# A change to a kernel

A Trainium2 kernel in raw Bass. Each change is traced through the code before it is run; then its result is given, and at the end why.

## The inputs

From the reference program:

~~~python
D_MODEL = 1024
BATCH = 1
SEQ = 256
DEPTH = 1
CHUNK = 64
Q_BLOCK = 128
SB_HEADS = 8
SB_HEAD_DIM = 64
SB_WIDTH = SB_HEADS * SB_HEAD_DIM
RW_HEADS = 8
RW_HEAD_DIM = 64
RW_WIDTH = RW_HEADS * RW_HEAD_DIM
W_LORA = 64
A_LORA = 64
G_LORA = 128
GN_EPS = RW_HEAD_DIM * 1e-5
N_BRANCH = 2
SB_COLS = 3 * SB_WIDTH
RW_COLS = 3 * RW_WIDTH + W_LORA + A_LORA + G_LORA
GATE_COLS = N_BRANCH * D_MODEL
IN_COLS = SB_COLS + RW_COLS + GATE_COLS
D_FF = ((8 * D_MODEL + 3 * 256 - 1) // (3 * 256)) * 256
RMS_EPS = 1e-6
D_MIX = D_MODEL
POOL_WIDTH = D_MIX // 4
POOL_WINDOWS = (2, 4, 8, 16)
N_POOL_GROUPS = len(POOL_WINDOWS)
POOL_GROUP_DIM = POOL_WIDTH // N_POOL_GROUPS
SSD_WIDTH = D_MIX - POOL_WIDTH
SSD_HEAD_DIM = 64
SSD_HEADS = SSD_WIDTH // SSD_HEAD_DIM
SSD_GROUPS = 4
SSD_HEADS_PER_GROUP = SSD_HEADS // SSD_GROUPS
SSD_STATE = 128
SSD_CONV = 4
SSD_CHUNK = 128
SSD_CONV_DIM = SSD_WIDTH + 2 * SSD_GROUPS * SSD_STATE
N_EXPERT_GROUPS = 4
EXPERTS_PER_GROUP = 8
TOP_K = 2
def setup_inputs(seed=0):
    out = dict(first_inputs(seed))
    for name, value in second_inputs(seed + 1).items():
        if name != "x":
            out[name + "_2"] = value
    return out
def setup_inputs(seed=0):
    import zlib
    import numpy as np
    out = dict(_drawn_inputs(seed))
    spreads = {}
    factors = {'lnx_b': 3.911, 'conv_b_2': 3.17, 'b_group_2': 8.0, 'b_router_2': 4.998, 'd_skip_2': 3.068}
    for name, (base, spread) in spreads.items():
        noise = np.random.default_rng([zlib.crc32(name.encode()), seed]).standard_normal(out[name].shape)
        drawn = base * np.exp(spread * noise) if base else spread * noise
        out[name] = __import__('jax').numpy.asarray(drawn.astype(out[name].dtype))
    for name, factor in factors.items():
        out[name] = (out[name] * factor).astype(out[name].dtype)
    return out
~~~

## The kernel

This version passes the check below. Parts that the changes do not touch are left out, as marked.

~~~python
import numpy as np
import concourse.bass as bass
from concourse import mybir
from contextlib import ExitStack
F32 = mybir.dt.float32
F32R = mybir.dt.float32r
U8 = mybir.dt.uint8
I32 = mybir.dt.int32
ALU = mybir.AluOpType
ACT = mybir.ActivationFunctionType
AX = mybir.AxisListType
P = 128
SEQ = 256
NT = SEQ // P
D = 1024
# ... lines 16 to 26 left out
EPS = 1e-6
# ... lines 28 to 39 left out
EF = 512
KE = EF // P
# ... lines 42 to 57 left out
CONST, NCONST = const_layout()
# ... lines 59 to 127 left out
    for mm in RW_ORDER:
# ... lines 129 to 135 left out
    for mm in range(2):
# ... lines 137 to 228 left out
        for name, w, first, last in buffers:
# ... lines 230 to 245 left out
def build(nc, A, out):
    BANK = plan_banks()
    ctx = ExitStack()
    with ctx:
        sems = {}
        def S(name):
            if name not in sems:
                sems[name] = ctx.enter_context(nc.semaphore(name))
            return sems[name]
        start = {}
        def sb(name, shape, dt=F32):
            start[name] = -(-nc.sbuf_base // 32) * 32
            return ctx.enter_context(nc.sbuf_tensor(name, shape, dt))
        def rounded(name, shape, buffer, words=0):
            return nc.alloc_sbuf_tensor_at(name, [P] + shape, F32R, offset=start[buffer] + 4 * words)
        con = sb("con", [P, NCONST])
        lvl = sb("lvl", [P, 2 * LEVELS * P], U8)
        parcol = sb("parcol", [P, PARBLOCK[-1]])
        xres = sb("xres", [P, NT, D])
# ... lines 265 to 271 left out
        bank = [ctx.enter_context(nc.psum_tensor(f"bank{b}", [P, 512], F32)) for b in range(8)]
# ... lines 273 to 287 left out
        ss, ms, sd, rstd = ([tiny(4) for _ in range(7)] for _ in range(4))
# ... lines 289 to 291 left out
        gss, gms, spare, b_perm, slot_gate = tiny(8), tiny(8), tiny(3), tiny(16), tiny(1)
# ... lines 293 to 303 left out
        g1, g2, wua, gup, npost, fpost, fin = (B(n) for n in ("g1", "g2", "wua", "gup", "npost", "fpost", "fin"))
# ... lines 305 to 318 left out
        hi, hi_rw = ([rounded(f"{b}_high{n}", [SLOT], "arena", where[f"{b}{n}"][0]) for n in range(3)] for b in ("hi", "hrw"))
        fh, fT_lo = (rounded(n, [KF, SEQ], "arena", where[b][0]) for n, b in (("f_high", "fh"), ("f_low", "fT")))
        hT_hi = {n: rounded(f"h{n}_high", [KD, SEQ], "arena", where[f"hh{n}"][0]) for n in (0, 1, 2, 3)}
        hT0_lo, hT3_lo = (rounded(f"h{n}_low", [KD, SEQ], "arena", where[f"hl{n}"][0]) for n in (0, 3))
        osb_hi, osb_lo, orw_hi, orw_lo = (rounded(n, [PAIRS, SEQ], "arena", where[b][0]) for n, b in (
            ("osb_high", "osbh"), ("osb_low", "osb"), ("orw_high", "orwh"), ("orw_low", "orw")))
        hT_lo, ring_lo = rounded("h_low", [KD, SEQ], "hT"), rounded("ring_low", [RING, SLOT], "ring")
        merged_hi = rounded("merged_high", [KD, SEQ], "arena", where["mgh"][0])
        merged_lo = [rounded(f"merged_low{n}", [4, SEQ], "arena", where[f"gates{n}"][0]) for n in range(2)]
# ... lines 328 to 333 left out
        ys, ysq, mixT, gtmp = B("ys", NT), B("ysq", NT), B("mixT", KD), B("gtmp")
        ew = B("ew", 3)
        sa, ac, acT = B("sa", NT), B("ac", NT), B("acT", NT, KE)
        lg, gate, rs = B("lg", NT), B("gate", NT), B("rs")
        posq, gateq, onew, square_out = B("posq"), B("gateq"), B("onew", NT, 2), B("xh")[:, 0:D]
        hg = hT
# ... lines 340 to 346 stand in the diff
            if turn:
                pe.wait_ge(bank_free[b], turn)
            return bank[b]
        def full(key):
            return bank_full[BANK[key][0]], 1
        def filled(eng, key):
            b, turn = BANK[key]
            eng.wait_ge(bank_full[b], turn + 1)
            return bank[b]
# ... lines 356 to 369 left out
        for c, last in enumerate((("qk", 1), ("qk", 3), ("v", 1))):
# ... lines 371 to 379 left out
        stream("sb_out", [(0, cols(A["w_sb_out"][0], 0, D))], ("sem", "sb_used", 1))
# ... lines 381 to 398 left out
        for n, (key, parts, last) in enumerate(W):
# ... lines 400 to 445 left out
        out_tok = out[0].rearrange("(i p) d -> p i d", p=P)
        block = ctx.enter_context(nc.Block())
        @block.sync
        def _(sp):
            sp.dma_start(xres[:, :, :], x_tok).then_inc(S("x_in"), 16)
            def parameters(t):
                a = 0
                for name, r in PAR[t]:
                    src = A[name].rearrange("x y z -> (x y z)") if len(A[name].shape) == 3 else \
                        A[name].rearrange("x y -> (x y)")
                    sp.dma_start(parrow[a:a + r, t, :], src.rearrange("(r c) -> r c", c=P)).then_inc(S(f"par_in{t}"), 16)
                    a += r
            parameters(0)
            sp.dma_start(con[:, 0:P], A["consts"][:, 0:P]).then_inc(S("ident_in"), 16)
            freed_by = {}
            def bcast(dst, src, n):
                return sp.dma_start(dst, src.partition_broadcast(P)).then_inc(S(n), 16)
            for n, (key, parts, last) in enumerate(W):
                r = n % RING
                if n == 2:
                    sp.dma_start(con[:, P:NCONST], A["consts"][:, P:NCONST]).then_inc(S("con_in"), 16)
                    for t in range(1, NPAR):
                        parameters(t)
                if n == 3:
                    sp.dma_start(wua[0:64, :], A["w_up"][0]).then_inc(S("small_in"), 16)
                    sp.dma_start(wua[64:128, :], A["a_up"][0]).then_inc(S("small_in"), 16)
                    sp.dma_start(gup[:, :], A["g_up"][0]).then_inc(S("small_in"), 16)
                    sp.dma_start(B("lvlf"), A["levels"]).then_inc(S("lvl_in"), 16)
# ... lines 474 to 478 left out
                if key == ("ada", 3):
                    bcast(dtb, A["dt_bias_2"][0], "router_in")
                    sp.dma_start(wgr[:, :, 0:EG], A["w_group_2"][0].rearrange("(p k) c -> p k c", p=P)).then_inc(S("router_in"), 16)
                    sp.dma_start(wgr[:, :, EG:36], A["w_router_2"][0].rearrange("(p k) c -> p k c", p=P)).then_inc(S("router_in"), 16)
# ... lines 483 to 488 left out
                for c0, src in parts:
                    k, w = src.shape[1], src.shape[2]
                    dst = ring[:, r, c0:c0 + k * w].rearrange("p (k c) -> p k c", k=k)
                    sp.dma_start(dst, src).then_inc(slot_full[r], 16)
# ... lines 493 to 503 left out
            sp.wait_ge(S("gms"), NT)
            drained(sp, ("pm",))
            for x in (1, 0):
                if x == 0:
                    for r in range(RING):
                        filled(sp, freed_by[r])
                for c in range(KD // 2):
                    load_w13(0, c, x)
                for c in range(KE // 2):
                    load_w2(0, 0, c, x)
            sp.wait_ge(S("xn"), 8)
            for c in range(KE // 2):
                for x in range(2):
                    load_w2(1, 1, c, x)
            def next_w13(p):
                for c in range(KD // 2):
                    sp.wait_ge(S("w13_used"), p * 4 + (c + 1))
                    for x in range(2):
                        load_w13(p + 1, c, x)
            def next_w2(p, q, used):
                for c in range(KE // 2):
                    sp.wait_ge(S("w2_used"), used + (c + 1))
                    for x in range(2):
                        load_w2(p + 2, q, c, x)
            with sp.Fori(0, EP // 2 - 2) as it:
                for q in range(2):
                    next_w13(it * 2 + q)
                    next_w2(it * 2 + q, q, it * 4 + 2 * q)
            next_w13(EP - 4)
            next_w2(EP - 4, 0, 2 * (EP - 4))
            next_w13(EP - 3)
# ... lines 535 to 543 stand in the diff
            ident = K("ident")
            def keep_busy(ps, n):
                for _ in range(n):
                    mm(ps[:, 0:512], ident, con[:, 0:512], start=True, stop=True)
            def norm_transposes(s):
                for kk in range(4):
                    ps = write(pe, ("hT", s, kk))
                    if kk == 0:
                        keep_busy(ps, (0, 7, 10, 4)[s])
                    for k2 in range(2):
                        for i in range(NT):
# ... lines 555 to 557 left out
                            last = nc.tensor.transpose(ps[:, (k2 * NT + i) * P:(k2 * NT + i + 1) * P],
                                                       xn[s][:, i, k * P:(k + 1) * P], ident)
# ... lines 560 to 609 left out
            def to_columns(t):
# ... lines 611 to 613 left out
                nc.tensor.transpose(ps[:, 0:rows], parrow[0:rows, t, :], ident[0:rows, 0:rows]).then_inc(*full(("par", t)))
# ... lines 615 to 740 left out
            for j in range(2):
                gate_ps = write(pe, ("ga", j))
                for h in range(4 * j, 4 * j + 4):
# ... lines 744 to 755 left out
                    mm(ps[:, SEQ:SEQ + P], K("neg_suffix"), rz[:, h, SEQ:SEQ + P], start=False, stop=True,
                       skip_group_check=True).then_inc(*full(("l", h)))
# ... lines 758 to 760 left out
            for p in range(PAIRS):
# ... lines 762 to 765 left out
                for h in range(2):
                    d = DH * h
                    n = 2 * p + h
                    mm(ps[d:d + DH, 0:SEQ], vtok[:, 0, n * DH:(n + 1) * DH], az[:, n, 0:SEQ], start=True, stop=False,
                       skip_group_check=True)
# ... lines 771 to 991 left out
            for g in range(GRP):
                o, c0 = 64 * (g % 2), SEQ * (g // 2)
                mm(ps[o:o + 64, c0:c0 + SEQ], u[:, 0, g * 64:(g + 1) * 64], band[:, g, 0:SEQ], start=(g < 2), stop=False,
                   skip_group_check=True)
# ... lines 996 to 1083 left out
            keep_busy(ps, 5)
# ... lines 1085 to 1092 left out
                uses = max(t for bb, t in BANK.values() if bb == b) + 1
                pe.wait_ge(bank_free[b], uses)
            def clear_sums():
                pe.wait_ge(S("zero"), 1)
# ... lines 1097 to 1102 stand in the diff
                    for i in range(NT):
                        for x in (x_hi, x_lo):
                            last = mm(b[:, (k % 2) * SEQ:(k % 2 + 1) * SEQ], x[:, i, k * P:(k + 1) * P], one[:, i, :],
                                      start=(i == 0 and x is x_hi), stop=(i == NT - 1 and x is x_lo))
                    if k % 2:
                        last.then_inc(S("gathered"), 1)
            def both(b, x):
                return bank[b][x * CAP:(x + 1) * CAP, 0:512]
            def hidden(p, q, quads):
                pe.wait_ge(S("hg"), quads * 4)
                if not isinstance(p, int) or p > 0:
                    pe.wait_ge(S("ac_turned"), p)
                    pe.wait_ge(S("w_turned"), p)
# ... lines 1116 to 1123 left out
            def turn_ac(p):
                pe.wait_ge(S("ac"), p + 1)
                for f in range(KE):
                    last = nc.tensor.transpose(bank[6][:, f * P:(f + 1) * P], ac[:, 0, f * P:(f + 1) * P], ident)
                last.then_inc(S("turns"), 1)
            def turn_weights(q, quads):
                pe.wait_ge(S("onew"), quads)
                for i in range(NT):
                    last = nc.tensor.transpose(bank[7][:, i * P:(i + 1) * P], onew[:, i, q, :], ident)
                last.then_inc(S("w_turns"), 1)
            def expert_out(p, q, turn):
# ... lines 1135 to 1148 stand in the diff
                        for y in (y_hi[n], y_lo[:, n, :]):
                            last = mm(bank[2 * i + n][:, 0:512], oneT[:, i * P:(i + 1) * P], y, start=False, stop=False,
                                      skip_group_check=True)
                    if isinstance(p, int) and p == EP - 1:
                        last.then_inc(S("summed"), 1)
            keep_busy(bank[4], 5)
            pe.wait_ge(S("crowded"), 1)
            many = pe.value_load(crowded[0:1, 0:1])
            with pe.If(many > 0):
                clear_sums()
                with pe.Fori(0, EP // 2) as two:
                    for q in range(2):
# ... lines 1161 to 1163 left out
                        for x in range(2):
                            for i in range(NT):
                                for half in range(2):
                                    for k in range(KD):
                                        last = mm(bank[4 + 2 * i + half][:, 0:512], hT[:, k, i * P:(i + 1) * P],
                                                  w13s[x][:, k, half * EF:(half + 1) * EF], start=(k == 0), stop=(k == KD - 1))
                                    last.then_inc(S("hidden"), 1)
                            for i in range(NT):
                                pe.wait_ge(S("act_out"), it * 4 + (2 * x + i + 1))
                                for f in range(KE):
                                    last = nc.tensor.transpose(bank[4 + 2 * i][:, f * P:(f + 1) * P],
                                                               ac[:, i, f * P:(f + 1) * P], ident)
                                last.then_inc(S("turns"), 1)
                            for c in range(KE // 2):
                                pe.wait_ge(w2_full[q][c], two * 32 + 32)
                            for i in range(NT):
                                pe.wait_ge(S("turned"), it * 4 + (2 * x + i + 1))
                                for n in range(2):
                                    for f in range(KE):
                                        last = mm(bank[2 * i + n][:, 0:512], acT[:, i, f, :],
                                                  w2s[q][x][f // 2][:, f % 2, n * 512:(n + 1) * 512],
                                                  start=False, stop=False, skip_group_check=True)
                                if x == 1:
                                    last.then_inc(*((S("w13_used"), 4) if i == 0 else (S("w2_used"), 2)))
            with pe.Else():
                pe.wait_ge(S("x_split"), NT)
                pe.wait_ge(S("one"), 1)
# ... lines 1191 to 1197 stand in the diff
                with pe.Fori(0, EP // 2 - 1) as it:
                    p = it * 2 + 1
                    hidden(p, 1, it + 1)
                    pe.wait_ge(S("one"), it + 2)
                    pe.wait_ge(S("y_slots"), p * 2)
# ... lines 1203 to 1215 left out
                    expert_out(p, 0, it + 1)
                hidden(EP - 1, 1, EP // 2)
                combine(EP - 2)
# ... lines 1219 to 1224 stand in the diff
            A_ = nc.scalar.activation
            def bcast(dst, src, n):
                return act.dma_start(dst, src.partition_broadcast(P)).then_inc(S(n), 16)
            squares = [0]
            def next_square():
                if squares[0]:
                    act.wait_ge(S("sq"), squares[0])
                squares[0] += 1
            def pre_norm(n, ready, dump):
                for i in range(NT):
                    ready(i)
                    next_square()
                    A_(dump, xres[:, i, :], ACT.Square, accum_out=ss[n][:, i:i + 1]).then_inc(S("sq"), 1)
            def root(n):
                act.wait_ge(S("ms"), n + 1)
                A_(sd[n][:, 0:NT], ms[n][:, 0:NT], ACT.Sqrt).then_inc(S("sd"), 1)
            def load_root(n):
                act.wait_ge(S("sd"), 1)
                A_(spare[:, n:n + 1], sd[0][:, 0:1], ACT.Sqrt)
            def transposed(s, scale, bias):
                for kk in (0, 2):
                    ps = filled(act, ("hT", s, kk))
                    for k2 in range(2):
                        k = 2 * kk + k2
                        kw = {"bias": bias(k)} if bias else {}
                        ins = A_(hT[:, k, :], ps[:, k2 * SEQ:(k2 + 1) * SEQ], ACT.Identity, scale=scale(k), **kw)
                    ins.then_inc(*free(("hT", s, kk)))
            def post_norm(n, name):
                for j in range(4):
# ... lines 1254 to 1256 left out
                    A_(junk[:, 0:512], ps[:, :], ACT.Square, accum_out=ss[n][:, 2 * i + half:2 * i + half + 1]
                       ).then_inc(S("sq"), 1)
                root(n)
            def high_parts(n):
# ... lines 1261 to 1264 left out
                for a in range(2):
                    f = slice(a * words // 2, (a + 1) * words // 2)
                    A_(high_of(n)[:, f], ring[:, r, f], ACT.Copy).then_inc(S("high"), 1)
# ... lines 1268 to 1275 left out
            pre_norm(0, lambda i: act.wait_ge(S("x_in"), 16), junk)
# ... lines 1277 to 1281 left out
            A_(hT_hi[0][:, :, :], hT[:, :, :], ACT.Copy).then_inc(S("h0_high"), 1)
# ... lines 1283 to 1290 left out
            for j in RW_ORDER:
# ... lines 1292 to 1302 left out
                elif j == 3:
# ... lines 1304 to 1310 left out
                    for jj in range(2):
                        ps = filled(act, ("lg", jj))
                        A_(gT[:, 2 * jj:2 * jj + 2, :].rearrange("p a b -> p (a b)"), ps[:, :], ACT.Copy).then_inc(*free(("lg", jj)))
                    act.wait_ge(S("kk_raw"), 1)
                    A_(tmp, kkT, ACT.Square).then_inc(S("kk_sq"), 1)
                elif j == 0:
                    ps = filled(act, ("kn",))
                    A_(nmr[0:HEADS, :], ps[0:HEADS, 0:SEQ], ACT.Sqrt).then_inc(*free(("kn",)))
# ... lines 1319 to 1321 left out
            A_(aT, cum, ACT.Exp, scale=DECAY).then_inc(S("e_inc"), 1)
            A_(lw, lw, ACT.Exp, scale=DECAY).then_inc(S("e_exc"), 1)
            A_(tmp, cum, ACT.Exp, scale=-DECAY).then_inc(S("e_inv"), 1)
            A_(pc, total, ACT.Exp, scale=DECAY).then_inc(S("pc"), 1)
# ... lines 1326 to 1330 left out
            A_(cum, cum, ACT.Exp, scale=DECAY).then_inc(S("e_suf"), 1)
# ... lines 1332 to 1343 left out
            def to_tokens(i):
                ps = filled(act, ("tok", i, 0))
                A_(zb[:, i, :, DH:P], ps[:, :].rearrange("p (h d) -> p h d", h=HEADS), ACT.Copy).then_inc(*free(("tok", i, 0)))
                ps = filled(act, ("tok", i, 1))
                A_(btok[:, i, :], ps[:, :], ACT.Copy).then_inc(*free(("tok", i, 1)))
# ... lines 1349 to 1358 left out
            def ada_rows(c):
# ... lines 1360 to 1363 left out
                A_(dst, src, ACT.Copy).then_inc(*free(("ad", c)))
            for p in range(PAIRS):
# ... lines 1366 to 1368 left out
                A_(osb[:, p, :], ps[:, 0:SEQ], ACT.Copy).then_inc(*free(("o", p)))
            c = 1
            for i in range(NT):
# ... lines 1372 to 1385 left out
                for q in range(2):
# ... lines 1387 to 1389 left out
                    A_(tk[:, 4 * q:4 * q + 4, :], v[:, :, DH:P], ACT.Copy).then_inc(*free(("u", i, q)))
                ps = filled(act, ("y", i))
                A_(yT[:, :, i * P:(i + 1) * P], ps[:, :].rearrange("p (h t) -> p h t", h=4), ACT.Copy).then_inc(*free(("y", i)))
            for j in range(2):
                drained(act, ("m", j))
            A_(tmp, yT, ACT.Square).then_inc(S("y_sq"), 1)
            A_(hT_hi[3][:, :, :], hT[:, :, :], ACT.Copy).then_inc(S("h3_high"), 1)
# ... lines 1397 to 1400 left out
            A_(osb_hi[:, :, :], osb, ACT.Copy).then_inc(S("osb_high"), 1)
# ... lines 1402 to 1404 left out
            A_(nmr[0:HEADS, :], nmr[0:HEADS, :], ACT.Sqrt).then_inc(S("y_sd"), 1)
# ... lines 1406 to 1411 left out
            A_(orw_hi[:, :, :], orw, ACT.Copy).then_inc(S("orw_high"), 1)
# ... lines 1413 to 1415 left out
            for dm in range(KD):
                act.wait_ge(S("merged"), dm + 1)
                A_(merged_hi[:, dm, :], gates[dm], ACT.Copy).then_inc(S("merged_high"), 1)
# ... lines 1419 to 1422 left out
            pre_norm(2, lambda i: act.wait_ge(S("x_new"), i + 1), junk)
# ... lines 1424 to 1428 left out
            for f in range(KF):
# ... lines 1430 to 1433 left out
                if f % 2:
                    drained(act, ("ff", f - 1))
                    drained(act, ("ff", f))
                    A_(fh[:, f - 1:f + 1, :], fT[:, f - 1:f + 1, :], ACT.Copy).then_inc(S("f_high"), 1)
# ... lines 1438 to 1442 left out
            pre_norm(4, lambda i: act.wait_ge(S("x_new"), 2 + i + 1), junk)
# ... lines 1444 to 1478 left out
            A_(dtmp, dtmp, ACT.Exp, scale=-1.0).then_inc(S("dt_e"), 1)
# ... lines 1480 to 1492 left out
            for i in range(NT):
                for a in range(2):
                    ps = filled(act, ("xt", i, a))
                    w = 512 if a == 0 else 256
                    A_(xtok[:, i, 512 * a:512 * a + w], ps[:, 0:w], ACT.Copy).then_inc(*free(("xt", i, a)))
            ps = filled(act, ("bt",))
            A_(btk, ps[:, :], ACT.Copy).then_inc(*free(("bt",)))
            for a in range(2):
                ps = filled(act, ("cst", a))
                A_(st[:, 384 * a:384 * a + 384], ps[:, 0:384], ACT.Copy).then_inc(*free(("cst", a)))
            for i in range(NT):
                act.wait_ge(S("gms"), i + 1)
                A_(gms[:, GRP * i:GRP * i + GRP], gms[:, GRP * i:GRP * i + GRP], ACT.Sqrt).then_inc(S("gsd"), 1)
                for a in range(2):
                    ps = filled(act, ("mt", i, a))
                    for c in range(4 if a == 0 else 2):
                        m = 4 * a + c
                        ins = A_(mixT[:, 2 + m, i * P:(i + 1) * P], ps[:, c * P:(c + 1) * P], ACT.Copy,
                                 scale=par("ssd_norm_w_2", m))
                    ins.then_inc(*free(("mt", i, a)))
            pre_norm(5, lambda i: act.wait_ge(S("x_new"), 4 + i + 1), junk)
            root(5)
            transposed(3, lambda k: modc[:, 32 + k:33 + k], lambda k: modc[:, 24 + k:25 + k])
            for i in range(NT):
                act.wait_ge(S("xn"), 6 + i + 1)
                A_(x_hi[:, i, :], xn[3][:, i, :], ACT.Copy).then_inc(S("x_high"), 1)
# ... lines 1519 to 1525 left out
            with act.If(many > 0):
                with act.Fori(0, EP) as it:
                    for x in range(2):
                        for i in range(NT):
                            act.wait_ge(S("hidden"), it * 8 + (4 * x + 2 * i + 2))
                            A_(sa[:, i, :], bank[4 + 2 * i][:, :], ACT.Silu).then_inc(S("sa"), 1)
                        for i in range(NT):
                            act.wait_ge(S("turns"), it * 4 + (2 * x + i + 1))
                            A_(acT[:, i, :, :], bank[4 + 2 * i][:, :].rearrange("p (f t) -> p f t", f=KE), ACT.Copy
                               ).then_inc(S("turned"), 1)
            with act.Else():
                def gathered(t, half, b):
                    act.wait_ge(S("gathered"), t * 4 + (2 * half + 1))
                    for k2 in range(2):
                        k = 4 * half + k2
                        ins = A_(hg[:, k, :], bank[b][:, k2 * SEQ:(k2 + 1) * SEQ], ACT.Identity, bias=modc[:, 24 + k:25 + k],
                                 scale=modc[:, 32 + k:33 + k])
                    ins.then_inc(S("hg"), 1)
                def silu(p):
                    act.wait_ge(S("w13_used"), p * 4 + 4)
                    A_(sa[:, 0, :], bank[6][:, :], ACT.Silu).then_inc(S("sa"), 1)
                def turned(p):
# ... lines 1548 to 1557 stand in the diff
                    slots_out(p)
                gathered(0, 0, 4)
                gathered(0, 1, 6)
                pair(0)
                with act.Fori(0, EP // 2 - 1) as it:
                    p = it * 2 + 1
                    silu(p)
                    gathered(it + 1, 0, 4)
                    turned(p)
                    gathered(it + 1, 1, 4)
                    slots_out(p)
# ... lines 1569 to 1576 stand in the diff
                _, words = split_words(n)
                pool.wait_ge(S("high"), 2 * n + 2)
                low_part(nc.gpsimd, n, 0, words).then_inc(S("in2_low"), 1)
            pool.wait_ge(S("csil"), 1)
# ... lines 1581 to 1585 left out
            for half in range(2):
                pool.wait_ge(S("att_ln"), half + 1)
                hs = slice(4 * half, 4 * half + 4)
# ... lines 1589 to 1594 left out
            eye = K("ident").unsqueeze(1).to_broadcast([P, HEADS, P])
# ... lines 1596 to 1603 left out
            for c in range(KF // 2):
                pool.wait_ge(S("f_high"), c + 1)
                f = slice(2 * c, 2 * c + 2)
                nc.gpsimd.tensor_tensor(fT_lo[:, f, :], fT[:, f, :], fh[:, f, :].bitcast(F32), ALU.subtract).then_inc(S("f_low"), 1)
# ... lines 1608 to 1610 left out
        def _(dve):
            V = nc.vector
            steps = [0]
            def link(ins):
                steps[0] += 1
                ins.then_inc(S("dve_step"), 1)
                dve.wait_ge(S("dve_step"), steps[0])
            def cast(ap, *shape):
                return ap.to_broadcast(list(shape))
            sq_seen = [0]
            def inverse_root(n, halves):
                sq_seen[0] += NT * halves
                dve.wait_ge(S("sq"), sq_seen[0])
                src = ss[n][:, 0:NT]
                if halves == 2:
                    v = ss[n].rearrange("p (i h) -> p i h", h=2)
                    link(V.tensor_tensor(ms[n][:, 0:NT], v[:, :, 0], v[:, :, 1], ALU.add))
                    src = ms[n][:, 0:NT]
                V.tensor_scalar(ms[n][:, 0:NT], src, 1.0 / D, EPS, ALU.mult, ALU.add).then_inc(S("ms"), 1)
                dve.wait_ge(S("sd"), n + 1)
                link(V.reciprocal(rstd[n][:, 0:NT], sd[n][:, 0:NT]))
            def pre_norm(n, s, spread=False):
                inverse_root(n, 1)
                for i in range(NT):
                    dst, src = xn[s][:, i, :], xres[:, i, :]
                    if spread:
                        dst, src = dst.rearrange("t (k p) -> t k p", k=KD), src.rearrange("t (p k) -> t k p", k=KD)
                    V.tensor_scalar(dst, src, rstd[n][:, i:i + 1], None, ALU.mult).then_inc(S("xn"), 1)
# ... lines 1639 to 1647 left out
            def transposed_low(s, scale, bias):
                for kk in range(4):
# ... lines 1650 to 1653 left out
                    for k2 in range(2):
# ... lines 1655 to 1658 left out
                        else:
                            ins = V.scalar_tensor_tensor(hT_lo[:, k, :], cols, scale(k), hT_hi[s][:, k, :].bitcast(F32), ALU.mult, ALU.subtract)
                    if bias:
                        link(ins)
                        ins = V.tensor_tensor(hT_lo[:, two, :], hT[:, two, :], hT_hi[s][:, two, :].bitcast(F32), ALU.subtract)
# ... lines 1664 to 1670 left out
            def post_norm(n, name, buf, weight):
                for j in range(4):
                    half, i = (j // 2, j % 2) if name == "mo" else (j % 2, j // 2)
                    ps = filled(dve, (name, i, half))
                    dve.wait_ge(S("sq"), sq_seen[0] + j + 1)
# ... lines 1676 to 1679 left out
                for i in range(NT):
                    V.scalar_tensor_tensor(xres[:, i, :], buf[:, i, :], rstd[n][:, i:i + 1], xres[:, i, :], ALU.mult, ALU.add
                                           ).then_inc(S("x_new"), 1)
# ... lines 1683 to 1693 left out
            V.tensor_tensor(hT0_lo[:, :, :], hT[:, :, :], hT_hi[0][:, :, :].bitcast(F32), ALU.subtract).then_inc(S("h0_low"), 1)
# ... lines 1695 to 1701 left out
            for n, j in enumerate(RW_ORDER):
                ps = filled(dve, ("rw", j))
                dve.wait_ge(S("rw_own"), n + 1)
                for h in range(2):
                    m = 2 * j + h
                    dst = shifted(m)[:, 1:SEQ]
                    ins = V.scalar_tensor_tensor(dst, ps[:, h * SEQ:(h + 1) * SEQ - 1], par("mu_rw", m), dst, ALU.mult, ALU.add)
# ... lines 1709 to 1734 left out
                elif j == 0:
                    drained(dve, ("kn",))
                    link(V.tensor_scalar(nmr[0:HEADS, :], nmr[0:HEADS, :], 1e-12, None, ALU.max))
                    V.reciprocal(nmr[0:HEADS, :], nmr[0:HEADS, :]).then_inc(S("kk_inv"), 1)
# ... lines 1739 to 1752 left out
            V.tensor_tensor(lw, cum, lw, ALU.subtract).then_inc(S("ex"), 1)
            for j in (0, 1):
                drained(dve, ("rw", j))
            for m in range(4):
                ins = V.scalar_tensor_tensor(bon[:, m, :], rT[:, m, :], par("r_k", m), kT[:, m, :], ALU.mult, ALU.mult)
# ... lines 1758 to 1767 left out
            V.tensor_tensor(ch, cast(tot.unsqueeze(3), P, 4, 4, CH), ch, ALU.subtract).then_inc(S("to_end"), 1)
# ... lines 1769 to 1813 left out
            for i in range(NT):
                for h in range(HEADS):
                    ps = filled(dve, ("g", i, h))
                    V.tensor_tensor(gm[:, h, :], ps[:, :], K("gram_mask"), ALU.mult).then_inc(*free(("g", i, h)))
# ... lines 1818 to 1847 left out
                for p in range(PAIRS):
                    ins = V.scalar_tensor_tensor(phi[:, k - 1, p, :], K("ident"), pc[:, 4 * p + k:4 * p + k + 1],
# ... lines 1850 to 1860 left out
            for j in range(2):
                ps = filled(dve, ("m", j))
                V.tensor_tensor(yT[:, 2 * j:2 * j + 2, :], yT[:, 2 * j:2 * j + 2, :],
                                ps[:, :].rearrange("p (a b) -> p a b", a=2), ALU.subtract).then_inc(*free(("m", j)))
            dve.wait_ge(S("h3_high"), 1)
            V.tensor_tensor(hT3_lo[:, :, :], hT[:, :, :], hT_hi[3][:, :, :].bitcast(F32), ALU.subtract).then_inc(S("h3_low"), 1)
# ... lines 1867 to 1869 left out
            V.tensor_tensor(osb_lo[:, :, :], osb, osb_hi[:, :, :].bitcast(F32), ALU.subtract).then_inc(S("osb_low"), 1)
# ... lines 1871 to 1873 left out
            V.reciprocal(nmr[0:HEADS, :], nmr[0:HEADS, :]).then_inc(S("y_inv"), 1)
# ... lines 1875 to 1890 left out
            V.tensor_tensor(orw_lo[:, :, :], orw, orw_hi[:, :, :].bitcast(F32), ALU.subtract).then_inc(S("orw_low"), 1)
# ... lines 1892 to 1911 left out
            for i in range(NT):
                dve.wait_ge(S("x_new"), i + 1)
# ... lines 1914 to 1927 left out
            dve.wait_ge(S("x_new"), 4)
# ... lines 1929 to 1931 left out
            for j in range(7):
                drained(dve, ("xb", j))
                for d in range(1, 4):
                    for h in range(2):
                        m = 2 * j + h
                        ins = V.scalar_tensor_tensor(xs[:, m, d:SEQ], xraw[:, m, 0:SEQ - d], par("conv_w_2", (3 - d) * MX + m),
# ... lines 1938 to 1993 left out
            def gated_norm(i):
# ... lines 1995 to 1998 left out
                V.tensor_scalar(gms[:, g], gss[:, g], 1.0 / GW, EPS, ALU.mult, ALU.add).then_inc(S("gms"), 1)
# ... lines 2000 to 2017 left out
            for i in range(NT):
                for n in range(2):
                    f = slice(512 * n, 512 * n + 512)
                    ps = filled(dve, ("mx", i, n))
                    V.tensor_tensor(gtmp, ps[:, :], g1[:, f], ALU.mult).then_inc(*free(("mx", i, n)))
                    drained(dve, ("mx", i, n))
                    ins = V.tensor_tensor(xres[:, i, f], xres[:, i, f], gtmp, ALU.add)
                    if n == 1:
                        ins.then_inc(S("x_new"), 1)
                        dve.wait_ge(S("x_new"), 5 + i)
                    else:
                        link(ins)
            dve.wait_ge(S("x_new"), 6)
# ... lines 2031 to 2033 left out
            V.memset(rs[0:1, 0:1], 0.0).then_inc(S("zero"), 1)
            for kk in range(4):
                drained(dve, ("hT", 3, kk))
            for i in range(NT):
                dve.wait_ge(S("x_high"), i + 1)
                V.tensor_tensor(x_lo[:, i, :], xn[3][:, i, :], x_hi[:, i, :].bitcast(F32), ALU.subtract).then_inc(S("x_split"), 1)
# ... lines 2040 to 2057 left out
            V.tensor_tensor(ex_g, lg[:, :, 0:EG], cast(best_g.unsqueeze(2), P, NT, EG), ALU.subtract).then_inc(S("g_shift"), 1)
# ... lines 2059 to 2068 left out
            V.tensor_tensor(rtb[1][:, 0:NT], v2, v1, ALU.subtract).then_inc(S("v_gap"), 1)
# ... lines 2070 to 2085 left out
            for i in range(NT):
                link(V.tensor_copy(by_pair(gateq)[:, i], pairs(gate)[:, i]))
            ps = filled(dve, ("rk",))
            ranks = ps[:, 0:NT * EXPERTS].rearrange("p (i c) -> p i c", i=NT)
            for i in range(NT):
                link(V.scalar_tensor_tensor(by_pair(posq)[:, i], pairs(ranks)[:, i], 1.0, pairs(sel)[:, i], ALU.add, ALU.mult))
# ... lines 2092 to 2097 left out
            def in_rows(x):
                return x.rearrange("s (q f) -> s q f", f=KE)
            def by_row(x):
                return x.rearrange("s (f q) -> s q f", f=KE)
            with dve.If(many > 0):
                with dve.Fori(0, EP) as it:
                    for x in range(2):
                        for i in range(NT):
                            dve.wait_ge(S("sa"), it * 4 + (2 * x + i + 1))
# ... lines 2107 to 2113 stand in the diff
                    return buf[:, bass.ds(t * 8, 8)].unsqueeze(2).to_broadcast([P, 4 * NT, CAP])
                def by_slot(x):
                    return x.rearrange("p (y s) -> p y s", s=CAP)
                one_flat = by_slot(one[:, :, :].rearrange("p i c -> p (i c)"))
# ... lines 2118 to 2128 left out
                def gathered(t, half, b):
                    dve.wait_ge(S("gathered"), t * 4 + (2 * half + 2))
                    for k2 in range(2):
                        k = 4 * half + 2 + k2
                        ins = V.tensor_scalar(hg[:, k, :], bank[b][:, k2 * SEQ:(k2 + 1) * SEQ], modc[:, 32 + k:33 + k],
                                              modc[:, 24 + k:25 + k], ALU.mult, ALU.add)
                    ins.then_inc(S("hg"), 1)
                def activate(p):
                    dve.wait_ge(S("sa"), p + 1)
                    V.tensor_tensor(by_row(ac[:, 0, :]), in_rows(sa[:, 0, :]), in_rows(bank[7][:, :]), ALU.mult).then_inc(S("ac"), 1)
                def weights_turned(p):
                    dve.wait_ge(S("w_turns"), p + 1)
# ... lines 2141 to 2150 stand in the diff
                    slots_out(p)
                choose(0)
                gathered(0, 0, 5)
# ... lines 2154 to 2168 left out
                gathered(EP // 2 - 1, 1, 5)
                weights_turned(EP - 3)
                weigh(EP // 2 - 1)
# ... lines 2172 to 2193 stand in the diff
        'conv_b_2', 'dt_bias_2', 'a_log_2', 'd_skip_2', 'ssd_norm_w_2', 'w_out_2', 'w_group_2', 'b_group_2',
        'w_router_2', 'b_router_2', 'w13_2', 'w2_2', 'final_norm_w_2']
def kernel(**inputs):
# ... lines 2197 to 2210 left out
    out = nc.dram_tensor("out", (1, SEQ, D), _mybir.dt.from_np(_np.dtype("float32")), kind="ExternalOutput").ap()
# ... lines 2212 to 2214 left out
~~~

## The check

Each version is built for the chip and then run in the instruction-level simulator with its race detector on. The run must end, and the outputs must be finite and agree with the reference within bounds. A version can fail by a data race, a semaphore race, a deadlock, NaN or inf, wrong values, a read of memory that it has not written, or a refusal by the build. The simulator fills memory that was never written with NaN and refuses most reads of bytes that still belong to an earlier tile.

## Change 1, to the kernel above

~~~diff
--- before.py
+++ after.py
@@ -340,7 +340,9 @@
         one, oneT = rounded("one_r", [NT, 2 * P], "arena", where["one"][0]), rounded("one_turned", [SEQ], "arena", where["oneT"][0])
         x_hi, x_lo = (rounded(n, [NT, D], "arena", where[b][0]) for n, b in (("x_high", "xh"), ("x_low", "xn3")))
         y_hi = [rounded(f"y_high{n}", [512], "arena", where[b][0] + EF)[:, :] for n, b in enumerate(("sa", "ac"))]
-        y_lo = rounded("y_low", [2, 512], "con", CONST["gram_mask"][0])
+        a = CONST["gram_mask"][0]
+        y_out = con[:, a:a + D].rearrange("p (n c) -> p n c", n=2)
+        y_lo = rounded("y_low", [2, 512], "con", a)
         rtb = [B("rt", 8)[:, n] for n in range(8)]
         def write(pe, key):
             b, turn = BANK[key]
@@ -535,9 +537,11 @@
             next_w13(EP - 2)
             next_w2(EP - 3, 1, 2 * (EP - 3))
             for i in range(NT):
-                sp.wait_ge(S("y_out"), i + 1)
-                sp.dma_start(out_tok[:, i, :], xres[:, i, :]).then_inc(S("stored"), 16)
-            sp.wait_ge(S("stored"), 16 * NT)
+                for n in range(2):
+                    if (i, n) != (1, 1):
+                        sp.wait_ge(S("y_out"), 2 * i + n + 1)
+                        sp.dma_start(out_tok[:, i, n * 512:(n + 1) * 512], xres[:, i, n * 512:(n + 1) * 512]).then_inc(S("stored"), 16)
+            sp.wait_ge(S("stored"), 16 * 2 * NT)
         @block.tensor
         def _(pe):
             mm = nc.tensor.matmul
@@ -1097,6 +1101,12 @@
                 for b in range(4):
                     mm(bank[b][:, 0:512], rs[0:1, 0:1].to_broadcast([1, P]), gtmp[0:1, 0:512], start=True, stop=False,
                        skip_group_check=True)
+            def residual_sums():
+                pe.wait_ge(S("x_new"), 6)
+                for i in range(NT):
+                    for n in range(2):
+                        mm(bank[2 * i + n][:, 0:512], ident, xres[:, i, n * 512:(n + 1) * 512], start=True, stop=False,
+                           skip_group_check=True)
             def gather(half, b0):
                 for k in range(4 * half, 4 * half + 4):
                     b = bank[b0 + (k % 4) // 2]
@@ -1135,14 +1145,16 @@
                 pe.wait_ge(S("ac_turned"), p + 1)
                 for c in range(KE // 2):
                     pe.wait_ge(w2_full[q][c], turn * 32 + 32)
-                    for f in (2 * c, 2 * c + 1):
-                        for n in range(2):
+                    for n in range(2):
+                        for f in (2 * c, 2 * c + 1):
                             for x in range(2):
                                 last = mm(both(4 + n, x), acT[:, 0, f, x * CAP:(x + 1) * CAP],
                                           w2s[q][x][f // 2][:, f % 2, n * 512:(n + 1) * 512], start=(f == 0), stop=(f == KE - 1))
+                        if c == KE // 2 - 1 and n == 0:
+                            last.then_inc(S("y_first"), 1)
                     last.then_inc(S("w2_used"), 1)
             def combine(p):
-                pe.wait_ge(S("y_slots"), p * 2 + 2)
+                pe.wait_ge(S("y_low"), p * 2 + 2)
                 pe.wait_ge(S("w_turned"), p + 1)
                 for i in range(NT):
                     for n in range(2):
@@ -1191,7 +1203,7 @@
                 gather(0, 4)
                 gather(1, 6)
                 hidden(0, 0, 1)
-                clear_sums()
+                residual_sums()
                 turn_ac(0)
                 turn_weights(0, 1)
                 expert_out(0, 0, 0)
@@ -1219,6 +1231,7 @@
                 turn_ac(EP - 1)
                 turn_weights(1, EP // 2)
                 expert_out(EP - 1, 1, EP // 2 - 1)
+                keep_busy(bank[6], 3)
                 combine(EP - 1)
         @block.scalar
         def _(act):
@@ -1548,10 +1561,9 @@
                     act.wait_ge(S("turns"), p + 1)
                     A_(acT[:, 0, :, :], bank[6][:, :].rearrange("p (f t) -> p f t", f=KE), ACT.Copy).then_inc(S("ac_turned"), 1)
                 def slots_out(p):
-                    act.wait_ge(S("w_turned"), p + 1)
-                    act.wait_ge(S("w2_used"), p * 2 + 2)
                     for n in range(2):
-                        A_(y_hi[n], bank[4 + n][:, :], ACT.Copy, scale=slot_gate[:, 0:1]).then_inc(S("y_high"), 1)
+                        act.wait_ge(S("y_slots"), p * 2 + (n + 1))
+                        A_(y_hi[n], y_out[:, n, :], ACT.Copy).then_inc(S("y_high"), 1)
                 def pair(p):
                     silu(p)
                     turned(p)
@@ -1569,8 +1581,16 @@
                     pair(it * 2 + 2)
                 pair(EP - 1)
             load_root(2)
-            pre_norm(6, lambda i: act.wait_ge(S("x_new"), 6 + i + 1), square_out)
-            root(6)
+            for i in range(NT):
+                act.wait_ge(S("summed"), i + 1)
+                for n in range(2):
+                    next_square()
+                    A_(square_out[:, 0:512], bank[2 * i + n][:, :], ACT.Square, accum_out=ss[6][:, 2 * i + n:2 * i + n + 1]
+                       ).then_inc(S("sq"), 1)
+                act.wait_ge(S("ms"), 6 + i + 1)
+                A_(sd[6][:, i:i + 1], ms[6][:, i:i + 1], ACT.Sqrt).then_inc(S("sd"), 1)
+            act.wait_ge(S("y_out"), 2 * NT)
+            act.dma_start(out_tok[:, 1, 512:D], xres[:, 1, 512:D]).then_inc(S("stored"), 16)
         @block.gpsimd
         def _(pool):
             def whole_low(n):
@@ -2107,7 +2127,16 @@
                             V.scalar_tensor_tensor(by_row(ac[:, i, :]), in_rows(sa[:, i, :]), gate[:, i, bass.ds(it * 2 + x, 1)],
                                                    in_rows(bank[5 + 2 * i][:, :]), ALU.mult, ALU.mult).then_inc(S("act_out"), 1)
                 dve.wait_ge(S("w2_used"), 2 * EP)
-                V.memset(rs[0:1, 0:1], 0.0).then_inc(S("summed"), NT)
+                for i in range(NT):
+                    for n in range(2):
+                        f = slice(512 * n, 512 * n + 512)
+                        link(V.tensor_tensor(gtmp, bank[2 * i + n][:, :], g2[:, f], ALU.mult))
+                        ins = V.tensor_tensor(bank[2 * i + n][:, :], xres[:, i, f], gtmp, ALU.add)
+                        if n == 0:
+                            link(ins)
+                        else:
+                            ins.then_inc(S("summed"), 1)
+                            dve.wait_ge(S("summed"), i + 1)
             with dve.Else():
                 slot = K("slot").unsqueeze(1).to_broadcast([P, 4 * NT, CAP])
                 def of_quad(buf, t):
@@ -2141,10 +2170,17 @@
                     V.tensor_reduce(slot_gate, bank[7][:, 0:SEQ], AX.X, ALU.add)
                     V.tensor_scalar(oneT[:, :], bank[7][:, 0:SEQ], 0.0, None, ALU.is_gt).then_inc(S("w_turned"), 1)
                 def slots_out(p):
+                    dve.wait_ge(S("w_turned"), p + 1)
+                    for n in range(2):
+                        if n == 0:
+                            dve.wait_ge(S("y_first"), p + 1)
+                        else:
+                            dve.wait_ge(S("w2_used"), p * 2 + 2)
+                        V.scalar_tensor_tensor(y_out[:, n, :], bank[4 + n][:, :], slot_gate[:, 0:1], g2[:, n * 512:(n + 1) * 512],
+                                               ALU.mult, ALU.mult).then_inc(S("y_slots"), 1)
                     for n in range(2):
                         dve.wait_ge(S("y_high"), p * 2 + (n + 1))
-                        V.scalar_tensor_tensor(y_lo[:, n, :], bank[4 + n][:, :], slot_gate[:, 0:1], y_hi[n].bitcast(F32), ALU.mult,
-                                               ALU.subtract).then_inc(S("y_slots"), 1)
+                        V.tensor_tensor(y_lo[:, n, :], y_out[:, n, :], y_hi[n].bitcast(F32), ALU.subtract).then_inc(S("y_low"), 1)
                 def pair(p):
                     activate(p)
                     weights_turned(p)
@@ -2172,22 +2208,18 @@
                 slots_out(EP - 3)
                 pair(EP - 2)
                 pair(EP - 1)
-            for i in range(NT):
-                dve.wait_ge(S("summed"), i + 1)
+            dve.wait_ge(S("fin_in"), 16)
+            for i in range(NT):
+                sq_seen[0] += 2
+                dve.wait_ge(S("sq"), sq_seen[0])
+                link(V.tensor_tensor(ms[6][:, i:i + 1], ss[6][:, 2 * i:2 * i + 1], ss[6][:, 2 * i + 1:2 * i + 2], ALU.add))
+                V.tensor_scalar(ms[6][:, i:i + 1], ms[6][:, i:i + 1], 1.0 / D, EPS, ALU.mult, ALU.add).then_inc(S("ms"), 1)
+                dve.wait_ge(S("sd"), 6 + i + 1)
+                link(V.reciprocal(rstd[6][:, i:i + 1], sd[6][:, i:i + 1]))
                 for n in range(2):
                     f = slice(512 * n, 512 * n + 512)
-                    link(V.tensor_tensor(gtmp, bank[2 * i + n][:, :], g2[:, f], ALU.mult))
-                    ins = V.tensor_tensor(xres[:, i, f], xres[:, i, f], gtmp, ALU.add)
-                    if n == 1:
-                        ins.then_inc(S("x_new"), 1)
-                        dve.wait_ge(S("x_new"), 7 + i)
-                    else:
-                        link(ins)
-            dve.wait_ge(S("x_new"), 8)
-            inverse_root(6, 1)
-            dve.wait_ge(S("fin_in"), 16)
-            for i in range(NT):
-                V.scalar_tensor_tensor(xres[:, i, :], xres[:, i, :], rstd[6][:, i:i + 1], fin, ALU.mult, ALU.mult).then_inc(S("y_out"), 1)
+                    V.scalar_tensor_tensor(xres[:, i, f], bank[2 * i + n][:, :], rstd[6][:, i:i + 1], fin[:, f], ALU.mult, ALU.mult
+                                           ).then_inc(S("y_out"), 1)
 _INS = ['x', 'norm_mix_pre', 'w_in', 'b_gate', 'mu_rw', 'w0', 'w_up', 'a0', 'a_up', 'g_up', 'k_k', 'k_a', 'r_k',
         'lnx_w', 'lnx_b', 'w_sb_out', 'w_rw_out', 'w_o', 'norm_mix_post', 'norm_ffn_pre', 'w_ffn_gate', 'w_ffn_up',
         'w_ffn_down', 'norm_ffn_post', 'c_2', 'w_ada_2', 'b_ada_2', 'w_in_2', 'w_pool_2', 'pool_scale_2', 'conv_w_2',
~~~

### Trace

1. Hunks in order.
- Views: `y_out` is F32 over `con[:, a:a + D]`. `y_lo` covers the same 1024 words.
- SP: three half-row stores wait `y_out` 1, 2, 3. The fourth store moves to ACT. The final `stored` target is 16*2*2 = 64.
- PE `residual_sums`: identity times `xres` into banks 0 to 3 with start=True.
- PE `expert_out`: n moves outside f, and `y_first` is new. `combine` waits `y_low`.
- PE Else: `residual_sums` replaces `clear_sums`, and `keep_busy(bank[6], 3)` precedes the last `combine`.
- ACT `slots_out`: copies `y_out` into `y_hi`.
- ACT tail: squares from PSUM, a per-i root, and one store.
- DVE If branch: a loop replaces the memset that gave `summed` +NT, and it contains `link` calls.
- DVE `slots_out`: four instructions, incrementing `y_slots` then `y_low`.
- DVE tail: per-i norm, results written straight from PSUM to `xres`.

2. `y_out` and `y_lo` share bytes. Can the low part overtake the copy? For p=0, n=0: DVE writes `y_out` (`y_slots` 1), ACT waits 1 and copies (`y_high` 1), DVE waits 1 and subtracts in place. n=1 uses 2 and 2. For p=5 the waits are 11 and 12. Each element is read and written at its own address. "dve.wait_ge(S("y_high"), p * 2 + (n + 1))" closes it.

3. Can the next `y_out` overwrite bytes that `combine(p)` still reads? DVE waits `y_first` p+2 before that write. In the printed tail, `combine(EP - 2)` precedes `expert_out(EP - 1, ...)`. The Trainium skill's TensorE page says matmuls complete in program order, so that `y_first` follows the reads. The middle trip's full order lies in lines 1203 to 1215, left out; no fault is drawn from it.

4. `expert_out`: c=0 runs n=0 f=0,1, then n=1 f=0,1. c=1 runs n=0 f=2,3, then n=1 f=2,3. Each half of a bank starts at f=0 and ends at f=3. `y_first` sits on n=0, f=3, x=1; the final `w2_used` sits on n=1, f=3, x=1, a different instruction. DVE then reads bank 4 while PE writes bank 5: distinct banks, no collision. The later reuse of bank 4 waits `y_slots` p*2, now incremented by the only readers of banks 4 and 5.

5. `slot_gate` is written by a reduce with no increment of its own; the following `tensor_scalar` raises `w_turned`, and `slots_out` waits for it. On the strict FIFO VectorE queue the later instruction finishes after that reduce, so the value is there. The operands are one PSUM input, a scalar pointer and SBUF `g2`, which is legal. The lines that write `g2` are left out.

6. `residual_sums` waits `x_new` 6. The mixing stage raises it to 5 and 6 after each completed row, so `xres` is final. Each bank gets one start=True over all 128 partitions, and `combine` adds with start=False. The algebra agrees: `xres` plus the sum of gate times expert times `g2`. Dropping the `zero` wait matters only to `rs` and `gtmp`, which this path no longer reads.

7. `keep_busy(bank[6], 3)` writes bank 6 after `expert_out` waited `ac_turned` EP, so ACT's read of bank 6 is finished. It also reads `con[:, 0:512]` while DVE writes `y_out` for EP-1. Does that overlap? Only if `CONST["gram_mask"][0]` is below 512. `const_layout` is left out, so this remains a possible race, neither shown nor excluded.

8. Tail counts. Six earlier roots leave `ms` and `sd` at 6. For i=0 ACT waits `summed` 1, squares banks 0 and 1, and waits `ms` 7. DVE waits two more `sq`, sums, and raises `ms` to 7. ACT raises `sd` to 7, and DVE waits 7. For i=1 all of these are 8. DVE reads banks 0 and 1 after ACT's squares of them; ACT then goes to banks 2 and 3. The four `y_out` increments meet SP's 1, 2, 3 and ACT's 4. Three SP stores plus one ACT store give 64. These counts close.

9. Does `link` itself survive the runtime If? Its lines are "steps[0] += 1", "ins.then_inc(S("dve_step"), 1)", "dve.wait_ge(S("dve_step"), steps[0])". `steps[0]` counts while Python builds the program, in both branches; the semaphore moves only in the branch the chip runs. Before the change the If branch had no `link`: its printed lines raise only `act_out` and `summed`.

10. The new If loop holds `link(V.tensor_tensor(gtmp, ...))` for each n, and `link(ins)` when n is 0. Per i that is two at n=0 and one at n=1, so 3; over NT=2 it is 6. Let N be the count on entering the If. Along the taken If path the waits run N+1 to N+6 and are met.

11. Along the Else path those six instructions never run, so `dve_step` lacks six increments, yet `steps[0]` starts the Else code at N+6. Nothing printed in the Else adds six to `dve_step` or resets `steps[0]`. Any `link` hidden in the Else would already wait for a value six too high. Otherwise the first is the tail's "link(V.tensor_tensor(ms[6][:, i:i + 1], ...": with i=0 it raises `dve_step` to N+1 and then waits for N+7.

12. Can anything else supply the six? The printed increment of `dve_step` is on DVE inside `link`, and DVE is the engine standing in the wait. ACT then stands at "act.wait_ge(S("ms"), 6 + i + 1)" needing 7 with `ms` at 6. SP stands at `y_out` 1. No engine can move.

13. Which path is taken? "many = pe.value_load(crowded[0:1, 0:1])" selects it from the routing. `one` has 2P = 256 columns, and `[P, 4 * NT, CAP]` splits NT*256 into 8 blocks, so CAP is 64. With 256 tokens and TOP_K 2 over 32 experts, the mean is 16 per expert, four times below that. The factors 8.0 on `b_group_2` and 4.998 on `b_router_2` skew the routing, but the base values are not printed. If all tokens chose one group, the mean would be 64 and overflow probable. The capacity path is the ordinary one that the change tunes, so Else is the likelier path but not proved.

14. The crowded path, for completeness: DVE waits `w2_used` 2*EP, by which PE has finished. It forms the product in `gtmp`, writes the sum into the PSUM bank as fp32, and raises `summed` once per i. ACT takes banks 0 and 1 while DVE works on 2 and 3. That path closes in the printed lines.

15. Weighing. The fault met first is the count in `link`: on the Else path it stops DVE in every schedule, at the tail if not before. The `keep_busy` overlap is only possible, and hangs on an unseen layout. The version survives only if the check's routing overflows an expert. The forecast is a hang: VectorE waiting for six increments that belong to the branch not taken.

Verdict before the run: it deadlocks (chance of passing: 11 in 100).

### Result

The version deadlocked.

~~~text
DeadlockException: Deadlock detected!
simulate(): machine quiescent with 15 timeline(s) still parked — deadlock:
  Core 0: DVE waits for an instruction of its own.
  The program has branches, so an instruction said to be still to come may never run.
  Core 0: DVE is stuck at I-7757 (TensorScalarPtr, kernel.py:2216): dve_step (Sem247) is 84 and must be >= 90. DVE I-7
~~~

## Trying a fix

Steps 10 and 11 found this. The cut message's 84 and 90 are N+1 and N+7 with N = 83, at the tail's first `link`. The If branch's ordering needs a count outside `steps`; `y_low` moves and is waited only in the Else branch, so it serves.

~~~diff
--- before.py
+++ after.py
@@ -2131,8 +2131,10 @@
                     for n in range(2):
                         f = slice(512 * n, 512 * n + 512)
-                        link(V.tensor_tensor(gtmp, bank[2 * i + n][:, :], g2[:, f], ALU.mult))
+                        V.tensor_tensor(gtmp, bank[2 * i + n][:, :], g2[:, f], ALU.mult).then_inc(S("y_low"), 1)
+                        dve.wait_ge(S("y_low"), 3 * i + 2 * n + 1)
                         ins = V.tensor_tensor(bank[2 * i + n][:, :], xres[:, i, f], gtmp, ALU.add)
                         if n == 0:
-                            link(ins)
+                            ins.then_inc(S("y_low"), 1)
+                            dve.wait_ge(S("y_low"), 3 * i + 2)
                         else:
                             ins.then_inc(S("summed"), 1)
~~~

The tail's first wait falls to 84, which its own increment meets; the later ones fall by six too. In the If branch `y_low` climbs 1 to 6, each value awaited, and no new semaphore is allocated. The remaining risk is a fault behind the hang: values, or the possible `con` overlap of `keep_busy` in step 7. The tail counts close in step 8, so passing is likely. Chance of passing: 87 in 100.

The patched version passed the check.

The run confirms that the tail's waits are now met on the path taken in the check; nothing was run on a chip. The patch cures the fault and gives up nothing of the change: the six waits in the If branch stay, now on `y_low` instead of through `link`. The failing run took the Else branch, so on the same inputs the patched If lines were most likely not executed, and their six waits rest on reading. No other printed place needs mending.

## Why change 1 failed

The rule comes from the code: `link` raises `steps[0]` while Python builds the program, in both branches, but `dve_step` rises only when the instruction executes. Before the change the printed If branch held no `link`, so the target and the semaphore agreed on the Else path. On a chip the wait would be equally unsatisfiable, which the Trainium skill's hang page gives as a usual cause of hangs. Chip not run.

The trace in hindsight. Steps 9 to 12 decided it, and they hold. The result settles step 13's guess: the ordinary path was taken. It also settles step 11's doubt: no `link` in the Else stopped DVE first. The doubt of step 7, resting on the left-out `const_layout`, is settled: the same `keep_busy` is still in the patched version, whose run reported no race. Step 3 left the middle trip open because its lines are left out; the passing run reported nothing there. The crowded path of step 14 was not run in the failing version. Step 4 was wrong to call the two instructions of DVE's `slots_out` the only readers of banks 4 and 5: `gathered` on ACT also reads bank 4, and `gathered` on DVE reads bank 5. They are the only readers of the expert results there, and the verdict does not rest on this.

To carry over. When a helper that keeps its wait target in a Python counter is newly called inside a runtime If, count its executed increments along each branch and compare them with the next target on that path, whether that target stands in the other branch or after both.
